# A change to a kernel

A Trainium2 kernel in Tile. Each change is traced through the code before it is run; then its result is given, and at the end why.

## The reference

~~~python
import jax, jax.numpy as jnp
from jax import lax
import numpy as np
D_MODEL = 1024
BATCH = 1
SEQ = 1024
DEPTH = 1
GRID_W = 64
N_HEADS = 8
HEAD_DIM = 64
ATTN_WIDTH = N_HEADS * HEAD_DIM
CONV_WIDTH = D_MODEL // 2
CONV_K = 3
WIN_ROWS_MAX = 8
WIN_COLS = 16
Q_COL_BLOCK = 16
KEY_COL_SPAN = 32
D_FF = 4 * D_MODEL
EPS = 1e-6
NEG_INF = -1e30
PROJ_SPLITS = [ATTN_WIDTH, ATTN_WIDTH, ATTN_WIDTH, CONV_WIDTH, CONV_WIDTH, CONV_WIDTH, D_MODEL]
PROJ_WIDTH = 3 * ATTN_WIDTH + 3 * CONV_WIDTH + 2 * D_MODEL
kernel_name = "hybrid_natten2d_shortconv_gated_encoder"
def rms_norm(x, g):
    xf = x.astype(jnp.float32)
    xf = xf * lax.rsqrt(jnp.mean(xf * xf, axis=-1, keepdims=True) + EPS)
    return xf.astype(x.dtype) * g
def _na_indices(rows):
    kr = min(WIN_ROWS_MAX, rows)
    r = np.arange(rows)
    row_start = np.clip(r - kr // 2, 0, rows - kr)
    key_rows = row_start[:, None] + np.arange(kr)[None, :]
    rel_r = key_rows - r[:, None] + WIN_ROWS_MAX - 1
    ncb = GRID_W // Q_COL_BLOCK
    j = np.arange(ncb)
    cb_start = np.clip(j * Q_COL_BLOCK - WIN_COLS // 2, 0, GRID_W - KEY_COL_SPAN)
    key_cols = cb_start[:, None] + np.arange(KEY_COL_SPAN)[None, :]
    q_cols = j[:, None] * Q_COL_BLOCK + np.arange(Q_COL_BLOCK)[None, :]
    win_start = np.clip(q_cols - WIN_COLS // 2, 0, GRID_W - WIN_COLS)
    kc = key_cols[:, None, :]
    col_mask = (kc >= win_start[..., None]) & (kc < win_start[..., None] + WIN_COLS)
    rel_c = np.clip(kc - q_cols[..., None] + WIN_COLS - 1, 0, 2 * WIN_COLS - 2)
    key_tok = key_rows[:, None, :, None] * GRID_W + key_cols[None, :, None, :]
    key_tok = key_tok.reshape(rows, ncb, kr * KEY_COL_SPAN).astype(np.int32)
    mask = np.broadcast_to(col_mask[:, :, None, :], (ncb, Q_COL_BLOCK, kr, KEY_COL_SPAN))
    mask = mask.reshape(ncb, Q_COL_BLOCK, kr * KEY_COL_SPAN)
    return kr, key_tok, rel_r.astype(np.int32), rel_c.astype(np.int32), mask
def neighbourhood_attention(q, k, v, rpb):
    B, S, H, dh = q.shape
    rows = S // GRID_W
    kr, key_tok, rel_r, rel_c, mask = _na_indices(rows)
    ncb = GRID_W // Q_COL_BLOCK
    qb = q.reshape(B, rows, ncb, Q_COL_BLOCK, H, dh)
    kb = k[:, key_tok]
    vb = v[:, key_tok]
    s = jnp.einsum('brjqhd,brjkhd->bhrjqk', qb, kb).astype(jnp.float32) * (dh ** -0.5)
    bias = rpb[:, rel_r[:, None, None, :, None], rel_c[None, :, :, None, :]]
    bias = bias.reshape(H, rows, ncb, Q_COL_BLOCK, kr * KEY_COL_SPAN).astype(jnp.float32)
    s = jnp.where(jnp.asarray(mask), s + bias[None], NEG_INF)
    p = jax.nn.softmax(s, axis=-1).astype(v.dtype)
    o = jnp.einsum('bhrjqk,brjkhd->brjqhd', p, vb)
    return o.reshape(B, S, H * dh)
def short_gated_conv(cb, cc, ch, w):
    z = cc * ch
    zp = jnp.pad(z, ((0, 0), (1, 1), (0, 0)))
    conv = zp[:, :-2] * w[0] + zp[:, 1:-1] * w[1] + zp[:, 2:] * w[2]
    return cb * conv
def setup_inputs(seed: int = 0) -> dict:
    key = jax.random.key(seed)
    ks = jax.random.split(key, 16)
    f32 = jnp.float32
    def nrm(k, shape, scale):
        return jax.random.normal(k, shape, f32) * scale
    return {
        "x": nrm(ks[0], (BATCH, SEQ, D_MODEL), 1.0),
        "norm1_g": 1.0 + nrm(ks[1], (DEPTH, D_MODEL), 0.02),
        "w_in": nrm(ks[2], (DEPTH, D_MODEL, PROJ_WIDTH), D_MODEL ** -0.5),
        "q_norm_g": 1.0 + nrm(ks[3], (DEPTH, HEAD_DIM), 0.02),
        "k_norm_g": 1.0 + nrm(ks[4], (DEPTH, HEAD_DIM), 0.02),
        "rpb": nrm(ks[5], (DEPTH, N_HEADS, 2 * WIN_ROWS_MAX - 1, 2 * WIN_COLS - 1), 0.5),
        "conv_w": nrm(ks[6], (DEPTH, CONV_K, CONV_WIDTH), CONV_K ** -0.5),
        "w_attn_branch": nrm(ks[7], (DEPTH, ATTN_WIDTH, D_MODEL), ATTN_WIDTH ** -0.5),
        "w_conv_branch": nrm(ks[8], (DEPTH, CONV_WIDTH, D_MODEL), CONV_WIDTH ** -0.5),
        "w_o": nrm(ks[9], (DEPTH, D_MODEL, D_MODEL), D_MODEL ** -0.5),
        "norm2_g": 1.0 + nrm(ks[10], (DEPTH, D_MODEL), 0.02),
        "w_mlp_in": nrm(ks[11], (DEPTH, D_MODEL, D_FF), D_MODEL ** -0.5),
        "w_mlp_out": nrm(ks[12], (DEPTH, D_FF, D_MODEL), D_FF ** -0.5),
    }
def reference(x, norm1_g, w_in, q_norm_g, k_norm_g, rpb, conv_w, w_attn_branch,
              w_conv_branch, w_o, norm2_g, w_mlp_in, w_mlp_out):
    B, S, _ = x.shape
    split_pts = [int(p) for p in np.cumsum(PROJ_SPLITS)]
    for l in range(DEPTH):
        u = rms_norm(x, norm1_g[l])
        proj = u @ w_in[l]
        q, k, v, cb, cc, ch, ga, gb = jnp.split(proj, split_pts, axis=-1)
        q = rms_norm(q.reshape(B, S, N_HEADS, HEAD_DIM), q_norm_g[l])
        k = rms_norm(k.reshape(B, S, N_HEADS, HEAD_DIM), k_norm_g[l])
        v = v.reshape(B, S, N_HEADS, HEAD_DIM)
        y_a = neighbourhood_attention(q, k, v, rpb[l]) @ w_attn_branch[l]
        y_b = short_gated_conv(cb, cc, ch, conv_w[l]) @ w_conv_branch[l]
        merged = jax.nn.sigmoid(ga) * y_a + jax.nn.sigmoid(gb) * y_b
        x = x + merged @ w_o[l]
        h = rms_norm(x, norm2_g[l]) @ w_mlp_in[l]
        x = x + jnp.square(jax.nn.relu(h)) @ w_mlp_out[l]
    return x
_drawn_inputs = setup_inputs
def setup_inputs(seed=0):
    import zlib
    import numpy as np
    out = dict(_drawn_inputs(seed))
    spreads = {}
    factors = {'norm1_g': 2.842, 'q_norm_g': 22.906, 'k_norm_g': 28.354, 'norm2_g': 12.19, 'rpb': 34.065}
    for name, (base, spread) in spreads.items():
        noise = np.random.default_rng([zlib.crc32(name.encode()), seed]).standard_normal(out[name].shape)
        drawn = base * np.exp(spread * noise) if base else spread * noise
        out[name] = __import__('jax').numpy.asarray(drawn.astype(out[name].dtype))
    for name, factor in factors.items():
        out[name] = (out[name] * factor).astype(out[name].dtype)
    return out
~~~

## The kernel

This version passes the check below. Parts that the changes do not touch are left out, as marked.

~~~python
from contextlib import ExitStack
from itertools import islice
import numpy as np
import concourse.bass as bass
import concourse.tile as tile
from concourse import mybir
from concourse.bass_isa import ReduceOp
from concourse._compat import with_exitstack
F32 = mybir.dt.float32
F16 = mybir.dt.float16
BF16 = mybir.dt.bfloat16
I32 = mybir.dt.int32
AF = mybir.ActivationFunctionType
OP = mybir.AluOpType
AX = mybir.AxisListType.X
D = 1024
S = 1024
H = 8
HD = 64
FF = 4096
EPS = 1e-6
NEG = -1e30
EXP = 0x7F800000
def plan():
    def block(w, groups, per=2, tiles=8, first=0):
        return [(w, first + k, per, groups) for k in range(0, tiles, per)]
# ... lines 27 to 40 left out
def encoder_block(ctx: ExitStack, tc: tile.TileContext, x, weights, cols, gqk, g2, rel, masks, out):
    nc = tc.nc
    V, A, G, T, SP = nc.vector, nc.scalar, nc.gpsimd, nc.tensor, nc.sync
    base = ctx.enter_context(tc.tile_pool(name="base", bufs=1))
    rawp = ctx.enter_context(tc.tile_pool(name="rawp", bufs=5))
    wsp = ctx.enter_context(tc.tile_pool(name="wsp", bufs=2))
    dram = ctx.enter_context(tc.tile_pool(name="dram", bufs=1, space=bass.MemoryType.DRAM))
    psum = ctx.enter_context(tc.tile_pool(name="psum", bufs=2, space=bass.MemoryType.PSUM))
    ctx.enter_context(tc.manual_schedule())
    banks = {"d": 3, "s": 3, "o": 2}
    def bank(tag):
        return psum.tile([128, 512], F32, name="ps_" + tag, tag=tag, bufs=banks[tag])
    def bank16(tag):
        return psum.tile([128, 1024], F16, name="ps16_" + tag, tag=tag, bufs=banks[tag])
    rc = [0]
    def anybank():
        rc[0] += 1
        return bank("dsodsods"[rc[0] % 8])
    sc = base.tile([128, 512], F32, name="sc")
    sci = sc.bitcast(I32)
    area = {"keep": [0, 0, 144], "prep": [144, 144, 240], "tmp": [240, 240, 512]}
    def cols_of(kind, n):
        a = area[kind]
        if a[1] + n > a[2]:
            assert kind != "keep"
            a[1] = a[0]
        a[1] += n
        return slice(a[1] - n, a[1])
    def keep(n=1):
        return cols_of("keep", n)
    def tmp(n=1):
        return cols_of("tmp", n)
    def at(c, i, n=1):
        return slice(c.start + i, c.start + i + n)
    def mul(a, b, out=None):
        out = out or tmp(a.stop - a.start)
        V.tensor_tensor(sc[:, out], sc[:, a], sc[:, b], op=OP.mult)
        return out
    def pow2(mx, top, s, inv, floor=True, more=0):
        if floor:
            V.tensor_scalar(sc[:, mx], sc[:, mx], 1e-30, None, op0=OP.max)
            yield
        V.tensor_scalar(sci[:, inv], sci[:, mx], EXP, None, op0=OP.bitwise_and)
        yield
        V.tensor_scalar(sci[:, s], sci[:, inv], -1.0, float((254 + top) << 23), op0=OP.mult, op1=OP.add)
        V.tensor_scalar(sci[:, inv], sci[:, inv], 1.0, float(-(top + more) * (1 << 23)), op0=OP.mult, op1=OP.add)
        yield
    fg, bg = [], []
    def advance(g):
        try:
            next(g)
            return True
        except StopIteration:
            return False
    def step(n=1):
        for _ in range(n):
            for g in list(fg):
                if not advance(g):
                    fg.remove(g)
    def tick(n=1):
        for _ in range(n):
            while bg and not advance(bg[0]):
                bg.pop(0)
    def drain():
        while fg:
            step()
    def flush():
        forced[0] = True
        while bg:
            tick()
            step()
        forced[0] = False
    late, units, forced = [], [0], [False]
    ones, turn = base.tile([128, 132], BF16, name="ones"), [0]
    V.memset(ones, 1.0)
    def ones_col():
        turn[0] = (turn[0] + 1) % 4
        return ones[:, 128 + turn[0]:129 + turn[0]]
    def all_sum(a, out, bk, floor):
        T.matmul(bk[:, 0:1], ones[:, 0:128], a, start=True, stop=True)
        yield
        V.tensor_scalar(sc[:, out], bk[:, 0:1], floor, None, op0=OP.max)
        yield
    def unit(mms, post=None, steps=0, ticks=0):
        for ps, l, r, a, b in mms:
            T.matmul(ps, l, r, start=a, stop=b)
        units[0] += 1
        settle()
        if post:
            late.append(post)
        for i in range(max(steps, ticks)):
            if i < steps:
                step()
            if i < ticks:
                tick()
    def settle():
        while late:
            late.pop(0)()
    wpool = {"ws": wsp}
    loads, loaded, done, vhome = [], [0], [0], []
    def load_into(t, ch, p):
        m = ch.widths[p][0] * ch.widths[p][1]
        SP.dma_start(t, bass.AP(tensor=weights.tensor, offset=weights.offset + ch.offs[p], ap=[[m, 128], [1, m]]))
    def load_upto(n):
        while loaded[0] < min(n, len(loads)):
            ch, p = loads[loaded[0]]
            loaded[0] += 1
            t = rawp.tile([128, 1024], F32, name="raw")
            load_into(t[:, :ch.widths[p][0] * ch.widths[p][1]], ch, p)
            ch.raw.append(t)
    class Chunk:
        def __init__(self, kind, widths, tag, rows, half, more):
            self.kind, self.bank = kind, {'Q': 'o', 'K': 's', 'C': 's'}.get(kind)
            self.tag, self.rows, self.widths, self.more = tag, rows, widths, more
            self.offs = []
            self.raw, self.ready, self.half, self.pool = [], more > 0, half, () if half is None else (1,)
        def prep(self):
            n = len(self.widths)
            nk = sum(k for k, _ in self.widths)
            rm, a, b, s = (cols_of("prep", i) for i in (nk, 1, 1, 1))
            self.inv = keep()
            tot = sum(k * w for k, w in self.widths)
            if self.kind in "QKCG":
                self.parts = wsp.tile([128, 2, tot], F16, name="w16_ws", tag="ws")
                for p, (k, w) in enumerate(self.widths):
                    A.activation(self.parts[:, 1, :k * w].bitcast(BF16), self.raw[p][:, :k * w], AF.Square,
                                 accum_out=sc[:, at(rm, p)])
                    yield
                V.tensor_reduce(sc[:, a], sc[:, at(rm, 0, n)], axis=AX, op=OP.add)
                c = ones_col()
                V.tensor_tensor(c, sc[:, a], sc[:, gm2], op=OP.mult)
                for _ in range(3):
                    yield
                yield from all_sum(c, b, bank(self.bank) if self.bank else anybank(), 1e-36)
                yield from pow2_half(b, 14, s, self.inv, more=self.more)
            else:
                yield from self.largest(rm, a, b)
                yield from pow2(b, 14, s, self.inv, self.kind != "V", more=self.more)
            V.tensor_scalar(sc[:, rm], sc[:, self.rows], sc[:, s], None, op0=OP.mult)
            yield
            if self.half is not None:
                if not self.half:
                    vhome.append(wsp.tile([128, 2, 2, tot], F16, name="w16_v", tag="ws"))
                self.parts = vhome[0][:, self.half]
            elif self.kind not in "QKCG":
                self.parts = wpool[self.tag].tile([128, 2, tot], F16, name="w16_" + self.tag, tag=self.tag)
            f = o = 0
            todo = []
            for p, (k, w) in enumerate(self.widths):
                todo.append((p, [(i * w, w, rm.start + o + i) for i in range(k)], f))
                f += k * w
                o += k
            prev, scaled = None, {}
            for it in todo + [None]:
                if prev:
                    p, parts, f = prev
                    for o, m, c in parts:
                        hi, lo = (self.parts[:, w, f + o:f + o + m] for w in range(2))
                        if p in self.pool:
                            G.tensor_tensor(lo, scaled[p][:, o:o + m], hi, op=OP.subtract)
                        else:
                            V.scalar_tensor_tensor(lo, self.raw[p][:, o:o + m], sc[:, c:c + 1], hi,
                                                   op0=OP.mult, op1=OP.subtract)
                    done[0] += 1
                    load_upto(done[0] + 5)
                if it:
                    p, parts, f = it
                    if p in self.pool:
                        scaled[p] = w1p.tile([128, 1024], F32, name="scaled", bufs=1)
                        for o, m, c in parts:
                            G.tensor_scalar(scaled[p][:, o:o + m], self.raw[p][:, o:o + m], sc[:, c:c + 1], 1.0,
                                            op0=OP.mult, op1=OP.mult)
                    for o, m, c in parts:
                        A.activation(self.parts[:, 0, f + o:f + o + m], self.raw[p][:, o:o + m], AF.Copy,
                                     scale=sc[:, c:c + 1])
                prev = it
                yield
        def largest(self, rm, a, b):
            o = 0
            for p, (k, w) in enumerate(self.widths):
                V.tensor_reduce(sc[:, at(rm, o, k)], self.raw[p][:, :k * w].rearrange("p (k w) -> p k w", k=k),
                                axis=AX, op=OP.max, apply_absolute_value=True)
                o += k
                yield
            while not self.ready:
                yield
            mul(rm, self.rows, rm)
            yield
            V.tensor_reduce(sc[:, a], sc[:, rm], axis=AX, op=OP.max, apply_absolute_value=True)
            if self.kind == "V":
                c = ones_col()
                V.tensor_copy(c, sc[:, a])
                yield from all_sum(c, b, bank("o"), 1e-30)
            else:
                G.partition_all_reduce(sc[:, b], sc[:, a], 128, ReduceOp.max)
                yield
    def push(*chunks):
        for ch in chunks:
            bg.append(ch.prep())
    rowsA, rowsB, rowsM = keep(4), keep(4), keep(8)
    consts = keep(20)
    g1, gm2 = at(consts, 0, 8), keep()
    rows = {"A": lambda j: rowsA, "B": lambda j: rowsB, "O": lambda j: rowsM}
    chunks, offset = {}, 0
    for (kind, j), pieces in plan():
        ch = chunks[kind, j] = Chunk(kind, [(nk, sum(n for _, n in cs)) for _, _, nk, cs in pieces],
# ... lines 247 to 259 left out
    wqk = pqk.enter_context(tc.tile_pool(name="pqk", bufs=2, side="right"))
    w1p = pln.enter_context(tc.tile_pool(name="pln", bufs=2, side="right"))
    xt = base.tile([128, 8, D], F32, name="xt", tag="Q")
    u16 = base.tile([128, 4, 2, D], F16, name="u16", tag="K")
    def load_x(b):
        SP.dma_start(xt[:, b], x[b * 128:(b + 1) * 128, :])
    gq = wqk.tile([128, 2, HD], F32, name="gq", bufs=1)
    warm = tmp()
    V.memset(sc[:, warm], 1.0)
    A.activation(sc[:, warm], sc[:, warm], AF.Sqrt)
    load_x(0)
    SP.dma_start(sc[:, consts], cols)
    load_upto(2)
    load_x(1)
# ... lines 274 to 276 left out
    load_upto(5)
    SP.dma_start(gq.rearrange("p a d -> p (a d)"), bass.AP(tensor=gqk.tensor, offset=gqk.offset,
                                                           ap=[[0, 128], [1, 2 * HD]]))
    for b in range(4, 8):
        load_x(b)
    idi = w1p.tile([128, 128], I32, name="idi", bufs=1)
    ident = w1p.tile([128, 128], F16, name="ident", bufs=1)
    G.iota(idi, pattern=[[1, 128]], base=0, channel_multiplier=-1)
    V.tensor_scalar(ident, idi, 0.0, None, op0=OP.is_equal)
    UT = base.tile([128, 2, 8, S], F16, name="uT", tag="U")
    VT = base.tile([128, 8, 2, 512], F16, name="vT", tag="V")
    def gain(g, top, s, inv):
        m = tmp()
        V.tensor_reduce(sc[:, m], g, axis=AX, op=OP.max, apply_absolute_value=True)
        yield
        V.tensor_scalar(sc[:, m], sc[:, m], 2.0 ** -20, None, op0=OP.max)
        yield
        yield from pow2(m, top, s, inv, floor=False)
# ... lines 295 to 308 left out
    def pow2_half(ss, top, s, inv, more=0):
        V.tensor_scalar(sci[:, ss], sci[:, ss], EXP, None, op0=OP.bitwise_and)
        yield
        V.tensor_scalar(sci[:, ss], sci[:, ss], 1.0, float(1 << 23), op0=OP.mult, op1=OP.add)
        yield
        V.tensor_scalar(sci[:, ss], sci[:, ss], 1, EXP, op0=OP.logical_shift_right, op1=OP.bitwise_and)
        yield
        V.tensor_scalar(sci[:, s], sci[:, ss], -1.0, float((190 + top) << 23), op0=OP.mult, op1=OP.add)
        V.tensor_scalar(sci[:, inv], sci[:, ss], 1.0, float((64 - top - more) << 23), op0=OP.mult, op1=OP.add)
        yield
    def norm(xin, sq, u):
        ss, y = tmp(), tmp()
        A.activation(sq, xin, AF.Square, accum_out=sc[:, ss])
        yield
        yield from rstd(ss, D, y, 10)
        A.activation(u[:, 0], xin, AF.Copy, scale=sc[:, y])
        yield
        V.scalar_tensor_tensor(u[:, 1], xin, sc[:, y], u[:, 0], op0=OP.mult, op1=OP.subtract)
    def ln_trans(u16, b, dst):
        for s in range(2):
            pt = bank16("o")
            for k in range(8):
                T.transpose(pt[:, k * 128:(k + 1) * 128], u16[:, s, k * 128:(k + 1) * 128], ident)
            o = dst[:, s, :, b * 128:(b + 1) * 128]
            i = pt.rearrange("p (k t) -> p k t", k=8)
            if s == 0:
                A.activation(o, i, AF.Copy)
            else:
                V.tensor_copy(o, i)
    def ln_turn(u16, b, dst):
        SP.dma_start_transpose(dst[:, :, :, b * 128:(b + 1) * 128].rearrange("p s k t -> p (s k) t"),
                               u16.rearrange("p s k -> p (s k)"))
    PASSES = ((0, 0), (0, 1), (1, 0))
    def group(ps, pairs):
        return [(ps, l, r, i == 0, i == len(pairs) - 1) for i, (l, r) in enumerate(pairs)]
    def tok_mms(ps, act, b, ch, nk, w, c, n=512):
        return group(ps, [(act(sa, k)[:, b * 128:(b + 1) * 128], ch.parts[:, sw, k * w + c:k * w + c + n])
                          for k in range(nk) for sa, sw in PASSES])
    def ch_mms(ps, act, half, ch, nk, w, c):
        return group(ps, [(ch.parts[:, sw, k * w + c:k * w + c + 128], act(sa, k)[:, half * 512:half * 512 + 512])
                          for k in range(nk) for sw, sa in PASSES])
    actU = lambda s, k: UT[:, s, k]
    sgq, isgq = keep(), keep()
    sq = w1p.tile([128, D], F32, name="sq", bufs=1)
    ln = [norm(xt[:, b], sq, u16[:, b % 4]) for b in range(8)]
    def ln_step(b, n=1):
        for _ in range(n):
            advance(ln[b])
    def qk_gain():
        g = gq[:, 0]
        V.tensor_tensor(g, g, gq[:, 1], op=OP.mult)
        yield
        yield from gain(g, 11, sgq, isgq)
    def v_unit(b, j, steps, ticks):
        ps = bank("ds"[b % 2])
        n, c = (512, 0) if j is None else (256, 256 * j)
        def post():
            hi, lo = (VT[:, b, s, c:c + n] for s in range(2))
            A.activation(hi, ps[:, :n], AF.Copy, scale=2.0 ** -20)
            V.scalar_tensor_tensor(lo, ps[:, :n], 2.0 ** -20, hi, op0=OP.mult, op1=OP.subtract)
        w = vhome[0] if j is None else vhome[0][:, j]
        unit(group(ps[:, :n], [(UT[:, sa, k, b * 128:(b + 1) * 128], w[..., sw, k * 256:(k + 1) * 256])
                               for k in range(8) for sa, sw in PASSES]), post, steps, ticks)
# ... lines 372 to 400 left out
    for p in range(11):
# ... lines 402 to 408 left out
        for q in (p,) if p < 6 else (2 * p - 6, 2 * p - 5):
            c = q // 2 + 3
            if c < 8 and q % 2 == 0:
                ln_step(c, 2)
                ln_turn(u16[:, c % 4], c, UT)
# ... lines 414 to 418 left out
    QD = base.tile([128, 4, 2, 2, S], F16, name="qD", tag="Q")
    KD = base.tile([128, 8, S], F16, name="kD", tag="K")
    pln.close()
    base2 = ctx.enter_context(tc.tile_pool(name="base2", bufs=1))
    BT = base2.tile([128, 2, 4, S], F16, name="bT", tag="B")
    pbias = ExitStack()
    wbias = pbias.enter_context(tc.tile_pool(name="pbias", bufs=2))
    mk = wbias.tile([128, 2, 384], BF16, name="mk", bufs=1)
    SP.dma_start(mk, masks)
    cneg, cinv = keep(), keep()
    V.tensor_scalar(sc[:, cneg], sc[:, isgq], -(2.0 ** -15), None, op0=OP.mult)
    V.tensor_scalar(sc[:, cinv], sc[:, sgq], 2.0 ** 15, None, op0=OP.mult)
    def bias_load(p):
        t = wbias.tile([128, 2, 3, 128], F32, name="bias")
        SP.dma_start(t.rearrange("p e b k -> p (e b k)"), rel[p])
        m = wbias.tile([128, 2, 384], F32, name="biasm")
        return t, m
    def bias_make(t, m, e):
        te = t[:, e].rearrange("p b k -> p (b k)")
        V.scalar_tensor_tensor(te, te, sc[:, cinv], mk[:, 0], op0=OP.mult, op1=OP.add)
        G.tensor_tensor(m[:, e], te, mk[:, 1], op=OP.add)
    bias = {0: bias_load(0)}
    def qk_vec(ps, inv, kind, res):
        qs = wqk.tile([128, 512], F32, name="qs", bufs=2)
        sq = wqk.tile([128, 512], F32, name="sq", bufs=1)
# ... lines 444 to 459 left out
        t = wqk.tile([128, 8, 2, r, HD], F16, name=kind + "16")
        q4 = q3[:, :, None, :].to_broadcast([128, 8, r, HD])
        A.activation(t[:, :, 0], q4, AF.Copy)
        yield
        V.tensor_tensor(t[:, :, 1], q4, t[:, :, 0], op=OP.subtract)
        res.append(t)
    q16 = {}
    todo = [("q", b) for b in range(8)] + [("k", b) for b in range(8)]
    def finish_qk(n):
        kind, b = todo[n]
        while not q16[n]:
            step()
        dst = QD.rearrange("p a e w t -> p (a e w) t") if kind == "q" else KD
        SP.dma_start_transpose(dst[:, :, b * 128:(b + 1) * 128], q16.pop(n)[0].rearrange("p h w r d -> p (h w r d)"))
    for n, (kind, b) in enumerate(todo):
        ch = cQ if kind == "q" else cK
# ... lines 476 to 479 left out
        def post(ps=ps, kind=kind, n=n, ch=ch):
            fg.append(qk_vec(ps, ch.inv, kind, q16[n]))
# ... lines 482 to 490 left out
    def conv_start(j):
        ch = cConv[j]
        ch.cwj = cols_of("prep", 3)
        V.tensor_scalar(sc[:, ch.cwj], sc[:, at(consts, 8 + 3 * j, 3)], sc[:, ch.inv], None, op0=OP.mult)
    conv_start(0)
    first = [bank("o"), bank("o")]
    for half in range(2):
        unit(ch_mms(first[half], actU, half, cConv[0], 8, 384, 0), None, 8, 0)
        finish_qk(13 + half)
    while not q16[15]:
        step()
    settle()
# ... lines 503 to 507 left out
    w2p = p2.enter_context(tc.tile_pool(name="p2", bufs=2))
    def perm(t, half=None):
        v = t.rearrange("p (r b c) -> p b r c", r=16, b=8)
        return v if half is None else v[:, 4 * half:4 * half + 4]
    def conv_post(j, g, half, ps, d):
        ch = cConv[j]
        p3 = ps.rearrange("p (b r c) -> p b r c", b=4, r=16)
        if g == 0:
            if half == 0:
                d["z"] = w2p.tile([128, S + 2], F32, name="z", bufs=1)
# ... lines 518 to 521 left out
        if g == 1:
            zn = perm(d["z"][:, 1:S + 1], half)
            V.tensor_tensor(zn, p3, zn, op=OP.mult)
            if half == 1:
                d["cv"] = w2p.tile([128, S], F32, name="cv", bufs=1)
                conv_tail.append(conv_taps(ch, d))
            return
        while not d.get("taps"):
            yield
        cv = d["cv"]
        V.tensor_tensor(perm(cv, half), p3, perm(cv, half), op=OP.mult)
        if half == 1:
            conv_tail.append(conv_split(j, cv))
    def conv_taps(ch, d):
        z, cv, c = d["z"], d["cv"], ch.cwj
        A.activation(cv, z[:, 0:S], AF.Copy, scale=sc[:, at(c, 0)])
        yield
        yield
        V.scalar_tensor_tensor(cv, z[:, 1:S + 1], sc[:, at(c, 1)], cv, op0=OP.mult, op1=OP.add)
        yield
        G.tensor_scalar(z[:, 2:], z[:, 2:], sc[:, at(c, 2)], 1.0, op0=OP.mult, op1=OP.mult)
        yield
        G.tensor_tensor(cv, cv, z[:, 2:], op=OP.add)
        yield
        d["taps"] = True
    def conv_split(j, cv):
# ... lines 548 to 559 left out
        yield
        G.tensor_tensor(bl, perm(cv), bh, op=OP.subtract)
    def conv_mms(first):
        for j in range(4):
# ... lines 564 to 568 left out
            for g in range(3):
                for half in range(2):
                    if j == 0 and g == 0:
                        ps = first[half]
                    else:
# ... lines 574 to 577 left out
    def conv_step(n):
        conv_live.extend(conv_q)
        conv_q.clear()
        while conv_live and not advance(conv_live[0]):
            conv_live.pop(0)
        for _ in range(n):
            if conv_tail and not advance(conv_tail[0]):
                conv_tail.pop(0)
    steps = [(p, i, e) for p in range(4) for i in range(8) for e in range(2)]
    N = len(steps)
    st, obank = {}, {}
    def rng(i):
        lo, hi = max(i - 1, 0), min(i + 1, 7)
        return lo, hi - lo + 1
    def at_qk(s):
        p, i, e = steps[s]
        lo, nb = rng(i)
        ps = bank("s")
        for w in range(2):
            T.matmul(ps[:, :nb * 128], QD[:, p, e, w, i * 128:(i + 1) * 128],
                     KD[:, 2 * p + e, lo * 128:(lo + nb) * 128], start=w == 0, stop=w == 1)
        st[s] = {"ps": ps, "n": nb * 128}
    def at_max(s):
        p, i, e = steps[s]
        d = st[s]
        t, m = bias[p]
        if 0 < i < 7:
            bm = m[:, e]
        else:
            bm = (t[:, e, 1:3] if i == 0 else t[:, e, 0:2]).rearrange("p b k -> p (b k)")
        z = d["z"] = w2p.tile([128, 384], F32, name="sz", bufs=5)
        d["mx"] = tmp()
        V.tensor_tensor_reduce(z[:, :d["n"]], d["ps"][:, :d["n"]], bm, sc[:, cneg], 3.0e38, OP.add, OP.min,
                               accum_out=sc[:, d["mx"]])
    def at_exp(s):
        d = st[s]
        if s % 2 == 0:
            d["sums"] = tmp(2)
        d["sm"] = at(st[s - s % 2]["sums"], s % 2)
        z = d["z"][:, :d["n"]]
        A.activation(z, z, AF.Exp, scale=-1.0, bias=sc[:, d["mx"]], accum_out=sc[:, d["sm"]])
    def at_recip(s):
        r = tmp(2)
        V.reciprocal(sc[:, r], sc[:, st[s]["sums"]])
        V.tensor_scalar(sc[:, r], sc[:, r], 2.0 ** 14, None, op0=OP.mult)
        st[s]["r"], st[s + 1]["r"] = at(r, 0), at(r, 1)
    def at_hi(s):
        d = st[s]
        n, e = d["n"], s % 2
        P = d["P"] = w2p.tile([128, 1536], F16, name="P16") if e == 0 else st[s - 1]["P"]
        d["hi"], d["lo"] = (P[:, (2 * e + w) * n:(2 * e + w + 1) * n] for w in range(2))
        A.activation(d["hi"], d["z"][:, :n], AF.Copy, scale=sc[:, d["r"]])
    def at_lo(s):
        d = st[s]
        V.scalar_tensor_tensor(d["lo"], d["z"][:, :d["n"]], sc[:, d["r"]], d["hi"], op0=OP.mult, op1=OP.subtract)
    def at_turn(s):
        d = st[s]
        PT = d["PT"] = w2p.tile([128, 12, 128], F16, name="PT")
        SP.dma_start_transpose(PT[:, :4 * d["n"] // 128], d["P"][:, :4 * d["n"]])
    def at_pv(s):
        p, i, _ = steps[s]
        lo, nb = rng(i)
        if i % 4 == 0:
            obank[p] = bank("o")
        O = obank[p]
        seq = [(k, sp, sv) for k in range(nb) for sp, sv in PASSES]
        for n, (k, sp, sv) in enumerate(seq):
            for e in range(2):
                hd = (2 * p + e) * HD
                T.matmul(O[64 * e:64 * e + 64, (i % 4) * 128:(i % 4 + 1) * 128],
                         VT[:, lo + k, sv, hd:hd + HD], st[s]["PT"][:, (2 * e + sp) * nb + k],
                         start=n == 0, stop=n == len(seq) - 1)
        for e in range(2):
            del st[s + e]
    def at_out(s):
        p, i, _ = steps[s]
        if i % 4 == 3:
            O = obank[p]
            half = slice((i // 4) * 512, (i // 4 + 1) * 512)
            hi, lo_ = QD[:, p, 0, 0, half], QD[:, p, 0, 1, half]
            A.activation(hi, O, AF.Copy, scale=2.0 ** -14)
            V.scalar_tensor_tensor(lo_, O, 2.0 ** -14, hi, op0=OP.mult, op1=OP.subtract)
    conv = conv_mms(first)
    def emit(n):
        for ps, l, r, a, b in islice(conv, n):
            T.matmul(ps, l, r, start=a, stop=b)
    for k in range(N + 11):
        p, w = k // 16, k % 16
        if p < 3 and w == 3:
            bias[p + 1] = bias_load(p + 1)
        if p < 3 and w in (9, 11):
            bias_make(*bias[p + 1], (w - 9) // 2)
        ok = lambda d: 0 <= k - d < N
        if ok(0):
            at_qk(k)
        emit(4)
        if ok(1):
            at_max(k - 1)
        if ok(4):
            at_hi(k - 4)
        if k % 2 and ok(3):
            at_recip(k - 3)
        if ok(5):
            at_lo(k - 5)
        if k % 2 == 0 and ok(6):
            at_turn(k - 6)
        if ok(1):
            at_exp(k - 1)
        conv_step(1)
        tick(1)
        emit(4 if k % 4 == 0 else 3)
        if k % 2 == 1 and ok(9):
            at_pv(k - 9)
        if k % 2 == 0 and ok(10):
            at_out(k - 10)
    emit(1000)
    while conv_live or conv_tail or conv_q:
        conv_step(1)
    flush()
    for k in range(4):
        V.tensor_scalar(sc[:, at(rowsA, k)], sc[:, cV[k // 2].inv], 2.0 ** 20, None, op0=OP.mult)
    for ch in cA + cB:
        ch.ready = True
    p2.close()
    pbias.close()
    p3 = ExitStack()
    wpool["wa"] = wpool["wb"] = p3.enter_context(tc.tile_pool(name="wab", bufs=2))
    w3p = p3.enter_context(tc.tile_pool(name="p3", bufs=2))
    M = (base.tile([128, 8, S], F16, name="mH", tag="K"), base.tile([128, 8, S], F16, name="mL", tag="V"))
    push(cA[0], cB[0])
    actA = lambda s, k: QD[:, k, 0, s]
    actB = lambda s, k: BT[:, s, k]
    def m_split(n, m, s):
        A.activation(M[0][:, n], m, AF.Copy, scale=sc[:, s])
        yield
        V.scalar_tensor_tensor(M[1][:, n], m, sc[:, s], M[0][:, n], op0=OP.mult, op1=OP.subtract)
    def m_done(n, m):
        mx, s = tmp(), tmp()
        V.tensor_reduce(sc[:, mx], m, axis=AX, op=OP.max, apply_absolute_value=True)
        yield
        yield from pow2(mx, 14, s, at(rowsM, n))
        yield from m_split(n, m, s)
    def gate_units(n, sg, post):
        j, cc = n // 2, (n % 2) * 128
        for g in range(2):
            for half in range(2):
                ps = anybank()
                def fin(ps=ps, g=g, half=half):
                    t = sg[g, half] = w3p.tile([128, 512], F32, name=f"sg{g}")
                    A.activation(t, ps, AF.Sigmoid, scale=sc[:, cG[j].inv])
                    post(g, half, t)
                unit(ch_mms(ps, actU, half, cG[j], 8, 512, 256 * g + cc), fin, 3, 3 if n < 7 else 6)
    def branch_units(n, post):
        j, cc = n // 2, (n % 2) * 128
        for g, act, ch in ((0, actA, cA[j]), (1, actB, cB[j])):
            for half in range(2):
                ps = anybank()
                unit(ch_mms(ps, act, half, ch, 4, 256, cc),
                     lambda ps=ps, g=g, half=half, ch=ch: post(g, half, ps, sc[:, ch.inv]), 2, 1)
    for n in range(8):
        j = n // 2
        if n % 2 == 0:
            if n:
                flush()
        if n % 2 == 0 and 0 < n < 6 or n == 1:
            push(cG[j + 1], cA[j + 1], cB[j + 1])
        sg, y, mt = {}, {}, []
        def add(half, t, sg=sg, mt=mt):
            if not mt:
                mt.append(w3p.tile([128, S], F32, name="m", bufs=1))
            m = mt[0]
            V.tensor_tensor(m[:, half * 512:half * 512 + 512], sg[0, half], t, op=OP.add)
        if n < 7:
            gate_units(n, sg, lambda g, half, t: None)
            if n == 0:
                flush()
            def post(g, half, ps, iv, sg=sg, add=add):
                t = sg[g, half]
                V.scalar_tensor_tensor(t, ps, iv, t, op0=OP.mult, op1=OP.mult)
                if g == 1:
                    add(half, t)
            branch_units(n, post)
            late.append(lambda n=n, mt=mt: fg.append(m_done(n, mt[0])))
        else:
# ... lines 762 to 764 left out
            def post(g, half, ps, iv, y=y):
                y[g, half] = w3p.tile([128, 512], F32, name=f"y{g}")
                A.activation(y[g, half], ps, AF.Copy, scale=iv)
            branch_units(n, post)
            X1 = base.tile([128, 8, D], F32, name="x1", tag="Q")
            for b in range(8):
                SP.dma_start(X1[:, b], x[b * 128:(b + 1) * 128, :])
            settle()
            drain()
# ... lines 774 to 788 left out
            def post7(g, half, t, add=add):
                V.tensor_tensor(t, t, y[g, half], op=OP.mult)
                if g == 1:
                    add(half, t)
# ... lines 793 to 799 left out
    w4p = p4.enter_context(tc.tile_pool(name="p4", bufs=2))
    g2b = w4p.tile([128, D], F32, name="g2b", bufs=1)
    SP.dma_start(g2b, bass.AP(tensor=g2.tensor, offset=g2.offset, ap=[[0, 128], [1, D]]))
    U2 = (base.tile([128, 4, 2, 4, 512], F16, name="u2T", tag="U"),
          w4p.tile([128, 3, 2, 4, 512], F16, name="u2x", bufs=1))
    HS = [dram.tile([128, 7, 4, 512], F32, name=f"hs{s}") for s in range(4)]
    actM = lambda s, k: M[s][:, k]
    actU2 = lambda f, s, k: U2[f // 4][:, f % 4, s, k]
    def sums(f, sub):
        z = [f[:, i] for i in range(7)]
        for o, a, b, op in ((5, 0, 2, OP.subtract), (2, 2, 3, OP.subtract), (4, 2, 0, OP.subtract), (6, 1, 4, OP.add)):
            sub.tensor_tensor(z[o], z[a], z[b], op=op)
            yield
    sg2, isg2 = keep(), keep()
    def g2_scale():
        yield from gain(g2b, 0, sg2, isg2)
        A.activation(g2b, g2b, AF.Copy, scale=sc[:, sg2])
    pair_done, fv = [0], []
    def pair(n):
# ... lines 819 to 823 left out
        yield from rstd(ss, D, y, 7)
        while pair_done[0] < n:
            yield
        if not n or n == 3:
            fv.append(((base if n else w4p).tile([128, 7, 512], F32, name="form", tag="V" if n else "as"),
                       (wsp if n else w4p).tile([128, 7, 2, 512], F16, name="v16", tag="ws" if n else "as")))
# ... lines 830 to 835 left out
        for a, b in ((0, 4), (4, 7)):
            A.activation(v[:, a:b, 0], f[:, a:b], AF.Copy)
            yield
            V.tensor_tensor(v[:, a:b, 1], f[:, a:b], v[:, a:b, 0], op=OP.subtract)
            yield
            SP.dma_start_transpose(U2[a // 4][:, :, :, :, 128 * n:128 * n + 128]
                                   .rearrange("p f s k t -> p (f s k) t"), v[:, a:b].rearrange("p f s k -> p (f s k)"))
        pair_done[0] = n + 1
    pe_done, ready = [-2], set()
    TAGS = ((base2, "B"), (base, "K"), (base, "V"))
    tsum = {}
    def gate(i):
        while pe_done[0] < i - 2 or (i == 2 and pair_done[0] < 4):
            yield
    def need(i):
        while i not in ready:
            assert bg
            forced[0] = True
            tick()
            step()
        forced[0] = False
    def sum_of(sm):
        b, a = cols_of("prep", 1), ones_col()
        V.tensor_reduce(sc[:, b], sc[:, sm], axis=AX, op=OP.add)
        V.tensor_copy(a, sc[:, b])
        return a, units[0]
    def scale_of(am, more):
        a, mark = am
        while units[0] < mark + 3 and not forced[0]:
            yield
        b, s, inv = cols_of("prep", 1), cols_of("prep", 1), keep()
        yield from all_sum(a, b, anybank(), 1e-36)
        yield from pow2_half(b, 14, s, inv, more)
        return s, inv
    P1 = {}
    def sums1(q):
        ch = c1[q]
        while q == 2 and pair_done[0] < 4:
            yield
        if q == 0:
            tsum[0] = w4p.tile([128, 1, 4, 512], F32, name="tsum", tag="as")[:, 0]
        elif q == 1 or q % 2 == 0:
            t = wsp.tile([128, 2, 4, 512], F32, name="tsum", tag="ws")
# ... lines 879 to 892 left out
    def prep1(q):
# ... lines 894 to 898 left out
        yield
        pool, tag = TAGS[q % 3]
        P = P1[q] = pool.tile([128, 7, 2, 512], F16, name="w16_1", tag=tag)
        view = lambda a, b, w: P[:, a:b, w]
        todo = [(0, 1, r[0][:, 0:1]), (1, 3, r[1]), (3, 5, t[:, 0:2]), (5, 7, t[:, 2:4])]
        prev = None
        for it in todo + [None]:
            if prev:
                a, b, w = prev
                V.scalar_tensor_tensor(view(a, b, 1), w, sc[:, s], view(a, b, 0), op0=OP.mult, op1=OP.subtract)
                if a == 1:
                    done[0] += 2
# ... lines 911 to 921 left out
    def proj(b, half, post=None):
        ps = anybank()
        def fin():
            o = X1[:, b, 512 * half:512 * half + 512]
            V.scalar_tensor_tensor(o, ps, sc[:, cO[half].inv], o, op0=OP.mult, op1=OP.add)
            if post:
                post()
        unit(tok_mms(ps, actM, b, cO[half], 8, 512, 0), fin, 6, 3)
    def wait(n):
        for _ in range(n):
            yield
    bg.extend([sums1(0), wait(6), prep1(0)])
    for b in range(8):
        proj(b, 0)
# ... lines 936 to 946 left out
    def h_done(q):
# ... lines 948 to 953 left out
        yield from sums(f, G)
        SP.dma_start(HS[q // 4][:, :, q % 4], f)
        live.remove(q)
        if q % 4 == 3:
# ... lines 958 to 962 left out
    def quad(q, c0=0, c1=512):
        need(q)
        if c0 == 0:
            while q - 2 in live:
                step()
            live.add(q)
            AS[q] = w4p.tile([128, 7, 512], F32, name="as", tag="as")
        ps = {}
        z = [AS[q][:, i, c0:c1] for i in range(7)]
        P = P1[q]
        def prod(i, f, w):
            ps[i] = anybank()[:, c0:c1]
            return group(ps[i], [(P[:, w, sw, k * 128:k * 128 + 128], actU2(f, sa, k)[:, c0:c1])
                                 for k in range(4) for sw, sa in PASSES])
        def post5():
            A.activation(z[3], ps[5], AF.Copy)
            V.tensor_tensor(z[1], z[3], z[5], op=OP.subtract)
        def post7():
            V.tensor_tensor(z[6], ps[7], z[5], op=OP.add)
            V.tensor_tensor(z[2], ps[4], z[6], op=OP.add)
            V.tensor_tensor(z[3], z[3], z[6], op=OP.subtract)
        def post3():
            V.tensor_tensor(z[1], ps[3], z[1], op=OP.add)
            if c1 == 512:
                fg.append(h_done(q))
        for i, f, w, post in (
                (1, 0, 0, lambda: A.activation(z[4], ps[1], AF.Copy)),
                (6, 4, 5, lambda: V.tensor_tensor(z[5], ps[6], z[4], op=OP.add)),
                (5, 2, 3, post5),
                (4, 3, 6, None),
                (2, 1, 1, lambda: V.tensor_tensor(z[0], ps[2], z[4], op=OP.add)),
                (7, 5, 4, post7),
                (3, 6, 2, post3)):
            unit(prod(i, f, w), post, 2, 5)
    def whole(q):
        quad(q)
        pe_done[0] = q + 1
    while pair_done[0] < 3:
        step()
    quad(0, 0, 256)
    quad(1, 0, 256)
    while pair_done[0] < 4:
        step()
    quad(0, 256, 512)
    pe_done[0] = 1
    quad(1, 256, 512)
    pe_done[0] = 2
    for q in range(2, 14):
        whole(q)
    OPS, X2 = {}, {}
    later = {}
    def w2x_load(s):
        pool = later["pool"] if s == 1 else wsp
        X2[s] = pool.tile([128, 4, 1024], F32, name="w2x", tag="w2x" if s == 1 else "ws", bufs=1 if s == 1 else 2)
        for i in range(4):
            load_into(X2[s][:, i], c2x[s], i)
    def h_load(n):
        s, f = n // 7, ORDER[n % 7][0]
        later["h", n] = later["hf"][:, n % 4]
        SP.dma_start(later["h", n], HS[s][:, f])
    ORDER = ((0, "w11"), (4, "t2"), (1, "w21"), (5, "t3"), (2, "t1"), (3, "t4"), (6, "w22"))
    def prep2(s):
        raw, x2 = c2[s].raw, X2[s]
        w11, w12 = raw[0:2], raw[2:4]
        w21, w22 = [x2[:, i] for i in range(2)], [x2[:, i] for i in range(2, 4)]
        while not r_ready[s]:
            yield
        Rs, iR = R[s]
        sm = cols_of("prep", 6)
        j = later["junk"]
        for i in range(4):
            A.activation(j[:, :1024], raw[i], AF.Square, scale=sc[:, iR], accum_out=sc[:, at(sm, i)])
            yield
        for i in range(2):
            A.activation(j, x2[:, 2 * i:2 * i + 2].rearrange("p a c -> p (a c)"), AF.Square, scale=sc[:, iR],
                         accum_out=sc[:, at(sm, 4 + i)])
            yield
        sw, inv = yield from scale_of(sum_of(sm), 0)
        fw = keep()
        mul(iR, sw, fw)
        c2[s].inv = inv
        yield
        T2 = None
        for o, (f, name) in enumerate(ORDER):
            n = 7 * s + o
            i = 16 + n
            yield from gate(i)
            while ("h", n) not in later:
                yield
            pool, tag = TAGS[i % 3]
            P = OPS[i] = pool.tile([128, 2, 2, 2048], F16, name="ops", tag=tag)
            if n and n + 2 < 28:
                h_load(n + 2)
            hf = later.pop(("h", n)).rearrange("p k t -> p (k t)")
            A.activation(P[:, 1, 0], hf, AF.Copy, scale=sc[:, Rs])
            yield
            w = {"w11": w11, "t1": w11, "t3": w12, "w21": w21, "w22": w22}.get(name) or [T2[:, i] for i in range(2)]
            for i2 in range(2):
                A.activation(P[:, 0, 0, 1024 * i2:1024 * i2 + 1024], w[i2], AF.Copy, scale=sc[:, fw])
            V.scalar_tensor_tensor(P[:, 1, 1], hf, sc[:, Rs], P[:, 1, 0], op0=OP.mult, op1=OP.subtract)
            yield
            for i2 in range(2):
                sl = slice(1024 * i2, 1024 * i2 + 1024)
                V.scalar_tensor_tensor(P[:, 0, 1, sl], w[i2], sc[:, fw], P[:, 0, 0, sl], op0=OP.mult, op1=OP.subtract)
                yield
            ready.add(i)
            if name == "w11":
                T2 = later["t2"]()
                for i2 in range(2):
                    G.tensor_tensor(w11[i2], w11[i2], w12[i2], op=OP.add)
                    G.tensor_tensor(T2[:, i2], w11[i2], w22[i2], op=OP.add)
                    yield
            elif name == "t2":
                for i2 in range(2):
                    G.tensor_tensor(w12[i2], w12[i2], w22[i2], op=OP.add)
                yield
            elif name == "t3":
                for i2 in range(2):
                    G.tensor_tensor(T2[:, i2], T2[:, i2], w21[i2], op=OP.add)
                yield
            elif name == "t1":
                done[0] += 4
                load_upto(done[0] + 5)
                if s < 3:
                    w2x_load(s + 1)
                    bg.append(prep2(s + 1))
            yield
    def first2():
        h0 = wsp.tile([128, 2, 4, 512], F32, name="h0", tag="ws")
        w2x_load(0)
        later["h", 0] = h0[:, 0]
        SP.dma_start(h0[:, 0], HS[0][:, 0])
        later["t2"] = lambda: h0[:, 1].rearrange("p (a k) t -> p a (k t)", a=2)
        later["junk"] = g2b.bitcast(BF16)
        yield from wait(12)
    bg.append(first2())
    bg.append(prep2(0))
    whole(14)
    whole(15)
    later["hf"] = base.tile([128, 4, 4, 512], F32, name="hf", tag="U")
    h_load(1)
    h_load(2)
    settle()
    while live:
        step()
    p4.close()
    p5 = ExitStack()
    w5p = later["pool"] = p5.enter_context(tc.tile_pool(name="p5", bufs=1, reuse_waits="tile"))
    acc = {i: w5p.tile([128, 4, 512], F32, name=f"acc{i}") for i in (1, 6, 7)}
    t2 = w5p.tile([128, 2, 1024], F32, name="t2")
    later["t2"] = lambda: t2
    later["junk"] = w5p.tile([128, 2048], BF16, name="junk")
    combined = set()
    PLACE = {2: ((0, 0),), 4: ((4, 512), (0, 512)), 5: ((4, 0),), 6: ((0, 512),)}
    SUM = {0: 1, 1: 6, 3: 7}
    def combine(j, o):
        x11, x12, x21, x22 = X1[:, j, :512], X1[:, j, 512:], X1[:, j + 4, :512], X1[:, j + 4, 512:]
        a1, a6, a7 = (acc[i][:, j] for i in (1, 6, 7))
        if o == 0:
            G.tensor_tensor(x11, x11, a1, op=OP.add)
        elif o == 1:
            V.tensor_tensor(a6, a6, a1, op=OP.add)
            yield
            G.tensor_tensor(x12, x12, a6, op=OP.subtract)
        else:
            V.tensor_tensor(a7, a7, a6, op=OP.add)
            yield
            G.tensor_tensor(x22, x22, a7, op=OP.subtract)
            V.tensor_tensor(x21, x21, a7, op=OP.add)
        combined.add((j, o))
        yield
    for n in range(28):
        s, o = n // 7, n % 7
        need(16 + n)
        P = OPS.pop(16 + n)
        inv = c2[s].inv
        for j in range(4):
            bk = anybank()
            for c, m in ((0, 256), (256, 256)) if n == 27 and j == 3 else ((0, 512),):
                ps = bk[:, c:c + m]
                def post(ps=ps, j=j, o=o, s=s, c=c, m=m, inv=inv):
                    if o in SUM:
                        t = acc[SUM[o]][:, j]
                        if s == 0:
                            A.activation(t, ps, AF.Copy, scale=sc[:, inv])
                        else:
                            V.scalar_tensor_tensor(t, ps, sc[:, inv], t, op0=OP.mult, op1=OP.add)
                        if s == 3:
                            fg.append(combine(j, o))
                        return
                    before = {2: 0, 4: 3, 5: 3, 6: 1}[o]
                    while s == 3 and (j, before) not in combined:
                        step()
                    for b, d in PLACE[o]:
                        t = X1[:, b + j, d + c:d + c + m]
                        V.scalar_tensor_tensor(t, ps, sc[:, inv], t, op0=OP.mult, op1=OP.add)
                    if s == 3:
                        b, d = PLACE[o][0]
                        r = (b + j) * 128
                        SP.dma_start(out[r:r + 128, d + c:d + c + m], X1[:, b + j, d + c:d + c + m])
                unit(group(ps, [(P[:, 1, sa, 512 * k + 128 * j:512 * k + 128 * j + 128],
                                 P[:, 0, sw, 512 * k + c:512 * k + c + m]) for k in range(4) for sa, sw in PASSES]),
                     post, 2, 4)
        pe_done[0] = 17 + n
    settle()
    p5.close()
def _masks():
    r = np.arange(16)[:, None, None, None, None]
    c = np.arange(8)[None, :, None, None, None]
    bb = np.arange(3)[None, None, :, None, None]
    kr = np.arange(16)[None, None, None, :, None]
    kc = np.arange(8)[None, None, None, None, :]
    start = np.clip(r - 4, 0, 8)
    row = (kr >= start) & (kr < start + 8)
    rel = 8 * bb + kc - c
    colm = (rel >= 0) & (rel <= 15)
    full = (16, 8, 3, 16, 8)
    row, colm = (np.broadcast_to(a, full).reshape(128, 384) for a in (row, colm))
    return np.stack([np.where(a, 0.0, NEG) for a in (row, colm)], 1).astype(mybir.dt.np(mybir.dt.bfloat16))
def kernel(x, norm1_g, w_in, q_norm_g, k_norm_g, rpb, conv_w, w_attn_branch, w_conv_branch, w_o,
# ... lines 1183 to 1210 left out
    args = {k[3:]: nc.dram_tensor(k, v.shape, mybir.dt.from_np(v.dtype), kind="ExternalInput").ap()
            for k, v in arrays.items()}
    args["out"] = nc.dram_tensor("out_y", (S, D), F32, kind="ExternalOutput").ap()
# ... lines 1214 to 1219 left out
~~~

## The check

Each version is built for the chip and then run in the instruction-level simulator with its race detector on. The run must end, and the outputs must be finite and agree with the reference within bounds. A version can fail by a data race, a semaphore race, a deadlock, NaN or inf, wrong values, a read of memory that it has not written, or a refusal by the build. The simulator fills memory that was never written with NaN and refuses most reads of bytes that still belong to an earlier tile. Tile gives a tile its slot at its first write; tiles of one tag take their slots in the order in which the code first writes them, while other ready work may be reordered; a deadlock over slots is found when the kernel is built. The race detector takes semaphore waits and drains, with what follows from them, as order. Queue order serves between TensorE's matmuls and transposes, except in the row-tile case below; on another engine it does not order a compute instruction's write after an earlier compute instruction's read, whatever the distance. It also counts as data races, when nothing orders them, two engines on one PSUM bank and 32-partition quadrant, reads included; two matmuls from different row tiles of one tiling mode into one bank and quadrant; and two Pool instructions in which different Q7 cores both read or both write the same 16 partitions, the cores being counted from each operand's start partition. A wait on an engine's compute instruction covers its earlier compute instructions. Most reads of SBUF or PSUM bytes last written under another tensor's name are refused, padding included.

## Change 1, to the kernel above

~~~diff
--- before.py
+++ after.py
@@ -169,7 +169,8 @@
                 V.tensor_reduce(sc[:, a], sc[:, at(rm, 0, n)], axis=AX, op=OP.add)
                 c = ones_col()
                 V.tensor_tensor(c, sc[:, a], sc[:, gm2], op=OP.mult)
-                for _ in range(3):
+                mark = units[0]
+                while units[0] < mark + 3 and not forced[0]:
                     yield
                 yield from all_sum(c, b, bank(self.bank) if self.bank else anybank(), 1e-36)
                 yield from pow2_half(b, 14, s, self.inv, more=self.more)
@@ -683,6 +684,7 @@
             at_turn(k - 6)
         if ok(1):
             at_exp(k - 1)
+        units[0] += 1
         conv_step(1)
         tick(1)
         emit(4 if k % 4 == 0 else 3)
@@ -1047,11 +1049,15 @@
             n = 7 * s + o
             i = 16 + n
             yield from gate(i)
+            pool, tag = TAGS[i % 3]
+            P = OPS[i] = pool.tile([128, 2, 2, 2048], F16, name="ops", tag=tag)
+            if n == 1:
+                later["h", 1] = P[:, 0].rearrange("p w m -> p (w m)").bitcast(F32).rearrange("p (k t) -> p k t", k=4)
+                SP.dma_start(later["h", 1], HS[0][:, ORDER[1][0]])
+                yield from wait(8)
             while ("h", n) not in later:
                 yield
-            pool, tag = TAGS[i % 3]
-            P = OPS[i] = pool.tile([128, 2, 2, 2048], F16, name="ops", tag=tag)
-            if n and n + 2 < 28:
+            if 1 < n < 26:
                 h_load(n + 2)
             hf = later.pop(("h", n)).rearrange("p k t -> p (k t)")
             A.activation(P[:, 1, 0], hf, AF.Copy, scale=sc[:, Rs])
@@ -1100,11 +1106,11 @@
     whole(14)
     whole(15)
     later["hf"] = base.tile([128, 4, 4, 512], F32, name="hf", tag="U")
-    h_load(1)
     h_load(2)
     settle()
     while live:
         step()
+    h_load(3)
     p4.close()
     p5 = ExitStack()
     w5p = later["pool"] = p5.enter_context(tc.tile_pool(name="p5", bufs=1, reuse_waits="tile"))
~~~

### Trace

1. The hunks.
 - Hunk 1: in `prep` for kinds Q, K, C, G, three yields become a wait for three units, or for `forced`.
 - Hunk 2: the attention loop adds `units[0] += 1`.
 - Hunk 3: in `prep2`, `P = OPS[i]` is made before the wait for `("h", n)`. For n = 1 the h tile is loaded into `P[:, 0]`, viewed as F32 [128, 4, 512]. The `h_load(n + 2)` now runs for n = 2..25.
 - Hunk 4: `h_load(1)` goes, and `h_load(3)` comes after the live drain.

2. Hunk 1: can the wait last for ever? `unit` adds one to `units[0]`, and hunk 2 adds one per attention trip, before `tick(1)`. A mark of 40 is passed at 43. `flush` and `need` set `forced[0] = True` before they tick, so both release it. The ticks of lines 401 to 418 are left out and are not judged. In the printed loops the wait ends.

3. Hunk 1: is the column from `ones_col()` safe over a longer wait? Four columns rotate. A reuse is a V write after a PE read of the same `ones` tile, and Tile orders that. The value would be lost only if four other calls came in between. `bg[0]` runs alone, so the preps are serial. Closed.

4. Hunk 2: `units[0]` is a Python counter that `scale_of` also reads, but later and only relative to its own mark. No instruction is added.

5. Hunk 3, shapes at n = 1: i = 17 and 17 % 3 = 2, so the slot is `base` tag "V". `P` is 2·2·2048·2 = 16384 bytes per partition. `P[:, 0]` is 8192 bytes, or 2048 F32, which is 4 × 512. That matches `HS[0][:, 4]`, also [4, 512]. The DMA moves F32 to F32 on SP, with no cast.

6. Slot: who held "V" before? It was `P1[14]` (14 % 3 = 2). `gate(17)` waits for `pe_done >= 15`, which `whole(14)` sets. The DMA is the first write of the new tile and waits on the release. At n = 0 and from n = 2 on, the earlier `tile()` call takes no slot, since the first write still follows the h wait.

7. Loads of h: n = 2 and n = 3 are loaded in the main code into `hf[:, 2]` and `hf[:, 3]`. Trip n = 2 loads 4 into `hf[:, 0]`, and trip 25 loads 27. All of 1..27 are covered. Trip n = 2 needs `pe_done` 16, which is set after `whole(15)`; its h wait yields until `h_load(2)`. No cycle appears.

8. Does hf survive in `P[:, 0]` until its last read at n = 1? In code order:
 - `A.activation(P[:, 1, 0], hf, ...)` reads all 8192 bytes. The output is in the other half, so this is right.
 - After a yield, `A.activation(P[:, 0, 0, 1024 * i2:...], w[i2], ...)` for i2 = 0, 1 writes bytes 0..4095 of `P[:, 0]`. Those are F32 elements 0..1023 of hf, its k = 0 and k = 1 blocks.
 - Then `V.scalar_tensor_tensor(P[:, 1, 1], hf, sc[:, Rs], P[:, 1, 0], ...)` reads all of hf.
 Tile keeps the traced order as a read after a write, so V reads the weights' fp16 pairs as F32. This is no race and no foreign tile: the bytes belong to `P` and are written. The second half, 4096..8191, is overwritten only later by `P[:, 0, 1, sl]` and is read intact.

9. What values result? An fp16 pair read as F32 takes its exponent from the odd element's five exponent bits followed by its top three mantissa bits. The weight scaling puts the norm near 2^14 over 128·8192 = 2^20 elements, so an element is about 2^3 to 2^4. "t2" is a sum of three blocks and reaches 64 and above in its tail. An fp16 at 64 has exponent 21 (10101), so F32 exponent 168 to 175, about 2^41 to 2^48. At 128 it is 2^49 or more. Times `Rs`, less hi, the result goes into an F16 tile whose largest finite value is 65504. `Rs` comes from `h_done`, partly left out. Even a `Rs` as small as 2^-30 leaves 2^19 for the tail, which is infinity in fp16.

10. Where does it go? Trip n = 1 of the last loop takes `P[:, 1, sa]` with sa = 1 as the stationary operand. Infinities of both signs, or against zero, sum to NaN in PSUM. Order o = 1 is in `SUM`, so this lands in `acc[6]`, then in X1's x12 and through a7 in x22 and x21, and so in `out`.

11. Remaining place: moving `h_load(3)` ahead of `p4.close()` writes only `hf`, tag "U", in `base`. Closed.

12. Forecast: the lo half of h at n = 1 is certain to be built from overwritten bytes, on every schedule. The overflow to inf is the likely first sign. Merely finite wrong values would need an `Rs` smaller still. The build should go through.

Verdict before the run: it produces NaN or inf (chance of passing: 3 in 100).

### Result

The version produced NaN or inf.

~~~text
NonfiniteError: the PE array's copy of I-8416's weights has 11705 nonfinite elements, 71.441650390625%
~~~

## Trying a fix

Steps 8 to 10 found it. I-8416's 11705 nonfinite weights, 71.44 percent of 128 × 128, fit a stationary slice of the n = 1 `P[:, 1, 1]`, built after the weights overwrote `hf` in `P[:, 0]`. That read must come before those writes.

~~~diff
--- before.py
+++ after.py
@@ -1064,7 +1064,7 @@
             yield
             w = {"w11": w11, "t1": w11, "t3": w12, "w21": w21, "w22": w22}.get(name) or [T2[:, i] for i in range(2)]
+            V.scalar_tensor_tensor(P[:, 1, 1], hf, sc[:, Rs], P[:, 1, 0], op0=OP.mult, op1=OP.subtract)
             for i2 in range(2):
                 A.activation(P[:, 0, 0, 1024 * i2:1024 * i2 + 1024], w[i2], AF.Copy, scale=sc[:, fw])
-            V.scalar_tensor_tensor(P[:, 1, 1], hf, sc[:, Rs], P[:, 1, 0], op0=OP.mult, op1=OP.subtract)
             yield
             for i2 in range(2):
~~~

Both reads of `hf` now precede every weight write in program order. At n = 1 the ScalarE writes wait for the VectorE read, and the later writes of `P[:, 0, 1, sl]` wait for ScalarE's results. No tile, load or byte is added and no wait cycle appears. The remaining risk is a fault the stop hid: the longer wait of hunk 1 shifts column and bank reuse, partly on lines left out. Chance of passing: 88 in 100.

The patched version passed the check.

The pass confirms that the order of the `hf` read and the weight writes was the fault, and the patch cures it. All four hunks stay, though no run tested any of them alone. At n = 1 ScalarE's weight writes now wait for VectorE's read, where before the patch that read waited for those writes. The patched version was not run on a chip.

## Why change 1 failed

The deciding rule comes from the code and from Tile's ordering: a write traced before a read delivers the new bytes, so correct ordering only makes the wrong value certain. A chip would compute the lo half from the same wrong bytes, so it is harmed too. In the original kernel `hf` lay in its own tile, tag "U", which made this order harmless.

The trace in hindsight. Step 8 decided it, by following the A writes over bytes 0 to 4095 before the V read; steps 5 and 6 hold as well, with i = 17 on tag "V" and `gate(17)` needing `pe_done` 15. Step 9 rested on an unseen `Rs` and looked at the tail. The share of nonfinite weights suggests that overflow reached typical weights too, if the block is the likely one: a weight of 16 to 32 already gives an F32 exponent field of 152 to 159. Step 10's NaN in PSUM and `out` was not reached, since the check stopped at the PE weights. The closures on `units[0]`, the slot and `h_load` agree with the pass of the patched version, which keeps those lines.

To carry over. When a staging load is moved into a part of the tile that the same loop body later fills, list every read of the staged view and check that each is traced before the first write over its bytes.
